# Start-up schedule with DMA transposes for the later rows, and deferred pooling arithmetic on the Vector engine

A Trainium2 kernel in raw Bass for eight cores, reviewed for correctness before it was run.

## The reference

~~~python
import math
import jax, jax.numpy as jnp
from jax import lax
import numpy as np
D_MODEL = 1024
BATCH = 4
SEQ = 4096
DEPTH = 1
N_META = 16
CONV_WIDTH = D_MODEL
CONV_KERNEL = 31
POOL_WIDTH = D_MODEL
POOL_WINDOWS = (2, 4, 8, 16)
N_POOL_GROUPS = len(POOL_WINDOWS)
POOL_GROUP_DIM = POOL_WIDTH // N_POOL_GROUPS
N_BRANCHES = 2
D_FF = int(math.ceil(8 * D_MODEL / 3 / 256) * 256)
D_IN = 2 * CONV_WIDTH + POOL_WIDTH + N_BRANCHES * D_MODEL
RMS_EPS = 1e-6
LN_EPS = 1e-5
kernel_name = "hybrid_conv_pool_gated_encoder_block"
def rms_norm(x, g):
    xf = x.astype(jnp.float32)
    y = xf * lax.rsqrt(jnp.mean(xf * xf, axis=-1, keepdims=True) + RMS_EPS)
    return (y * g.astype(jnp.float32)).astype(x.dtype)
def layer_norm(x, g, b):
    xf = x.astype(jnp.float32)
    mu = jnp.mean(xf, axis=-1, keepdims=True)
    xc = xf - mu
    var = jnp.mean(xc * xc, axis=-1, keepdims=True)
    y = xc * lax.rsqrt(var + LN_EPS)
    return (y * g.astype(jnp.float32) + b.astype(jnp.float32)).astype(x.dtype)
def conformer_conv(a_val, a_gate, w_dw, b_dw, ln_g, ln_b, w_conv_out):
    a = a_val * jax.nn.sigmoid(a_gate)
    pad = CONV_KERNEL // 2
    a = lax.conv_general_dilated(
        a, w_dw[:, None, :].astype(a.dtype),
        window_strides=(1,), padding=[(pad, pad)],
        dimension_numbers=("NWC", "WIO", "NWC"),
        feature_group_count=a.shape[-1]) + b_dw
    a = jax.nn.silu(layer_norm(a, ln_g, ln_b))
    return a @ w_conv_out
def multi_scale_pool(p, w_pool, pool_scale, w_pool_out):
    B, T, C = p.shape
    pf = p.astype(jnp.float32)
    cs = jnp.concatenate([jnp.zeros((B, 1, C), jnp.float32), jnp.cumsum(pf, axis=1)], axis=1)
    t = jnp.arange(T)
    outs = []
    for k, w in enumerate(POOL_WINDOWS):
        left = w // 2
        right = w - 1 - left
        lo = jnp.clip(t - left, 0, T)
        hi = jnp.clip(t + right + 1, 0, T)
        sl = slice(k * POOL_GROUP_DIM, (k + 1) * POOL_GROUP_DIM)
        csg = cs[..., sl]
        s = jnp.take(csg, hi, axis=1) - jnp.take(csg, lo, axis=1)
        cnt = (hi - lo).astype(jnp.float32)[None, :, None]
        outs.append(s / cnt - pf[..., sl])
    m = jnp.stack(outs, axis=2).astype(p.dtype)
    m = jnp.einsum("btgc,gcd->btgd", m, w_pool).reshape(B, T, C)
    return (m * pool_scale) @ w_pool_out
def setup_inputs(seed: int = 0) -> dict:
    key = jax.random.key(seed)
    ks = jax.random.split(key, 24)
    f32 = jnp.float32
    L, D = DEPTH, D_MODEL
    def nrm(k, shape, fan_in):
        return jax.random.normal(k, shape, f32) * (fan_in ** -0.5)
    def gain(k, shape):
        return 1.0 + 0.05 * jax.random.normal(k, shape, f32)
    return {
        "x": jax.random.normal(ks[0], (BATCH, SEQ, D), f32),
        "meta_tokens": jax.random.normal(ks[1], (N_META, D), f32),
        "g_mix": gain(ks[2], (L, D)),
        "w_in": nrm(ks[3], (L, D, D_IN), D),
        "b_gate": 0.02 * jax.random.normal(ks[4], (L, N_BRANCHES * D), f32),
        "w_dw": nrm(ks[5], (L, CONV_KERNEL, CONV_WIDTH), CONV_KERNEL),
        "b_dw": 0.02 * jax.random.normal(ks[6], (L, CONV_WIDTH), f32),
        "ln_g": gain(ks[7], (L, CONV_WIDTH)),
        "ln_b": 0.02 * jax.random.normal(ks[8], (L, CONV_WIDTH), f32),
        "w_conv_out": nrm(ks[9], (L, CONV_WIDTH, D), CONV_WIDTH),
        "w_pool": nrm(ks[10], (L, N_POOL_GROUPS, POOL_GROUP_DIM, POOL_GROUP_DIM), POOL_GROUP_DIM),
        "pool_scale": gain(ks[11], (L, POOL_WIDTH)),
        "w_pool_out": nrm(ks[12], (L, POOL_WIDTH, D), POOL_WIDTH),
        "w_o": nrm(ks[13], (L, D, D), D),
        "g_ffn": gain(ks[14], (L, D)),
        "w_ffn_gate": nrm(ks[15], (L, D, D_FF), D),
        "w_ffn_up": nrm(ks[16], (L, D, D_FF), D),
        "w_ffn_down": nrm(ks[17], (L, D_FF, D), D_FF),
        "g_final": gain(ks[18], (D,)),
    }
def reference(x, meta_tokens, g_mix, w_in, b_gate, w_dw, b_dw, ln_g, ln_b, w_conv_out,
              w_pool, pool_scale, w_pool_out, w_o, g_ffn, w_ffn_gate, w_ffn_up,
              w_ffn_down, g_final):
    B = x.shape[0]
    meta = jnp.broadcast_to(meta_tokens[None].astype(x.dtype), (B, N_META, D_MODEL))
    h = jnp.concatenate([meta, x], axis=1)
    c1 = CONV_WIDTH
    c2 = 2 * CONV_WIDTH
    c3 = c2 + POOL_WIDTH
    c4 = c3 + D_MODEL
    for l in range(DEPTH):
        u = rms_norm(h, g_mix[l])
        z = u @ w_in[l]
        gates = jax.nn.sigmoid(z[..., c3:] + b_gate[l])
        y_conv = conformer_conv(z[..., :c1], z[..., c1:c2], w_dw[l], b_dw[l],
                                ln_g[l], ln_b[l], w_conv_out[l])
        y_pool = multi_scale_pool(z[..., c2:c3], w_pool[l], pool_scale[l], w_pool_out[l])
        merged = gates[..., :D_MODEL] * y_conv + gates[..., D_MODEL:] * y_pool
        h = h + merged @ w_o[l]
        v = rms_norm(h, g_ffn[l])
        f = jax.nn.silu(v @ w_ffn_gate[l]) * (v @ w_ffn_up[l])
        h = h + f @ w_ffn_down[l]
    h = rms_norm(h, g_final)
    return h[:, N_META:, :]
~~~

## The kernel before

This version passed the check below.

~~~python
import numpy as np
import ml_dtypes
import concourse.bass as bass
import concourse.mybir as mybir
from concourse.bass_utils import run_bass_kernel_spmd
F32 = mybir.dt.float32
BF16 = mybir.dt.bfloat16
ALU = mybir.AluOpType
AF = mybir.ActivationFunctionType
D = 1024
KC = 8
SEQ = 4096
BATCH = 4
NMETA = 16
DFF = 2816
NFC = DFF // 128
NCORES = 8
TOK = 2048
TT = 1024
NT = TOK // TT
NB = TT // 512
HALO = 15
EXT = TT + 2 * HALO + 2
REPW = EXT - 3
EXTP = 1056
XROWS = TOK + EXT - TT
WINS = (2, 4, 8, 16)
RMS_EPS = 1e-6
LN_EPS = 1e-5
GRAN = 64
PSUM_G0 = 10_000_000
RING = 21
UNIT = 1024
PC_BGA, PC_BGB, PC_BDW, PC_LNG, PC_LNB, PC_PSC = 0, 8, 16, 24, 32, 40
PC_COLS = 48
P1_STEPS = ["v0", "v1", "p6", "v2", "p7", "c0", "v3", "c1", "w3", "p4", "v4", "c2", "p5", "v5", "c3", "w2",
            "p2", "v6", "c4", "v7", "c5", "p3", "w1", "p0", "c6", "w0", "p1", "c7"]
P2_STEPS = ["G0", "G1", "P0", "P1", "G2", "P2", "G3", "Y0.0", "Y1.0", "Y2.0", "Y0.1", "Y1.1", "Y2.1", "P3", "Y3.0", "Y3.1"]
for _c in range(4, KC):
    P2_STEPS += [f"G{_c}", f"P{_c}", f"Y{_c}.0", f"Y{_c}.1"]
START = """L3 B0 T0 I4 L4 A1 E0d B1 T1 I4 L5 A2 E1d B2 T2 L6 A3 B3 E2d T3 A4 W1 G00 E3d L7 A5 W1 B4 T4 H00 A6 E4a B5 T5
V00 C0 A7 W1 E5d G01 B6 T6 H01 A8 W1 E6a B7 T7 V01 G10 E7d B8 T8 W2 H10 E8d G02 H02 V10 G11 H11 V02 R0 V11
G12 H12 V12 S0""".split()
def unit_order():
    names = []
    for st in P1_STEPS:
        c = st[1:]
        if st[0] == "v":
            names += [f"val{c}", f"gate{c}"]
        elif st[0] == "p":
            names.append(f"pool{c}")
        elif st[0] == "c":
            names.append(f"cl{c}")
        elif st[0] == "w":
            names += [f"pr{2 * int(c)}", f"pr{2 * int(c) + 1}"]
    for st in P2_STEPS:
        c = st[1:].split(".")[0]
        if st[0] == "G":
            names += [f"gA{c}", f"gB{c}"]
        elif st[0] == "Y" and f"co{c}" not in names:
            names.append(f"co{c}")
    names += [f"wo{k}" for k in range(KC)]
    for f in range(NFC):
        names += [f"fg{f}", f"fu{f}"]
    names += [f"fd{h}_{t}" for h in range(2) for t in range(NFC // 2)]
    return names
UNITS = unit_order()
NU = len(UNITS)
class Prod:
    def __init__(self, sem, inc):
        self.sem = sem
        self.inc = inc
        self.count = 0
class Rec(Prod):
    def __init__(self, name, sem, is_pe=False):
        super().__init__(sem, 1)
        self.name = name
        self.is_pe = is_pe
        self.ops = []
        self.waited = {}
class Sched:
    def __init__(self, nc):
        self.nc = nc
        self.bases = {}
        self.lw = {}
        self.rd = {}
        self.gcache = {}
    def gran(self, ap):
        name = ap.tensor.name
        if name not in self.bases:
            return ()
        key = (name, ap.offset, tuple(ap.ap), str(ap.dtype))
        g = self.gcache.get(key)
        if g is not None:
            return g
        base = self.bases[name]
        esz = mybir.dt.size(ap.dtype)
        dims = [(int(s), int(c)) for (s, c) in list(ap.ap)[1:]]
        if not dims:
            dims = [(1, 1)]
        ls, lc = dims[-1]
        outer = dims[:-1]
        span = ((lc - 1) * abs(ls) + 1) * esz if ls != 0 else esz
        pitch, parts = int(ap.ap[0][0]), int(ap.ap[0][1])
        p0, free = (int(ap.offset) // pitch, int(ap.offset) % pitch) if pitch > 0 else (0, int(ap.offset))
        groups = range(p0 // 32, (p0 + parts - 1) // 32 + 1)
        offs = [free * esz]
        for (s, c) in outer:
            if s == 0 or c == 1:
                continue
            offs = [o + i * s * esz for o in offs for i in range(c)]
        gs = set()
        for o in offs:
            lo = (base + o)
            hi = lo + span
            gs.update(4 * t + q for t in range(lo // GRAN, (hi - 1) // GRAN + 1) for q in groups)
        g = frozenset(gs)
        self.gcache[key] = g
        return g
    def _deps(self, rg, wg, prod, val):
        deps = {}
        def upd(p, v):
            if deps.get(p, 0) < v:
                deps[p] = v
        lw, rd = self.lw, self.rd
        for g in rg:
            w = lw.get(g)
            if w is not None:
                upd(*w)
        for g in wg:
            w = lw.get(g)
            if w is not None:
                upd(*w)
            r = rd.get(g)
            if r:
                for p, v in r.items():
                    upd(p, v)
        for g in rg:
            r = rd.get(g)
            if r is None:
                rd[g] = {prod: val}
            else:
                r[prod] = val
        for g in wg:
            lw[g] = (prod, val)
            rd[g] = None
        return deps
    def _waits(self, rec, deps):
        for p, v in deps.items():
            if p is rec:
                if rec.is_pe:
                    continue
                assert v <= rec.count, "self-dependency on unsignaled op"
            if rec.waited.get(p, 0) >= v:
                continue
            rec.waited[p] = v
            rec.ops.append(("wait", p.sem, v))
    def _sets(self, reads, writes, xr, xw):
        rg = set(xr)
        for a in reads:
            rg.update(self.gran(a))
        wg = set(xw)
        for a in writes:
            wg.update(self.gran(a))
        return rg, wg
    def op(self, rec, fn, reads, writes, signal=True, xr=(), xw=()):
        rg, wg = self._sets(reads, writes, xr, xw)
        deps = self._deps(rg, wg, rec, rec.count + 1)
        self._waits(rec, deps)
        rec.ops.append(("ins", fn, signal))
        if signal:
            rec.count += 1
    def dma(self, rec, dsem, out_ap, in_ap, xr=(), xw=(), val=None):
        rg, wg = self._sets([in_ap], [out_ap], xr, xw)
        if val is None:
            val = dsem.count + 16
        deps = self._deps(rg, wg, dsem, val)
        self._waits(rec, deps)
        rec.ops.append(("dma", out_ap, in_ap, dsem.sem))
        dsem.count += 16
    def wait_prod(self, rec, prod):
        if prod.count > 0 and rec.waited.get(prod, 0) < prod.count:
            rec.waited[prod] = prod.count
            rec.ops.append(("wait", prod.sem, prod.count))
def replay(e, rec):
    for o in rec.ops:
        if o[0] == "wait":
            e.wait_ge(o[1], o[2])
        elif o[0] == "ins":
            r = o[1](e)
            if o[2]:
                r.then_inc(rec.sem, 1)
        else:
            e.dma_start(out=o[1], in_=o[2]).then_inc(o[3], 16)
def build_nc():
    nc = bass.Bass("TRN2", target_bir_lowering=False)
    S = Sched(nc)
    xe = nc.dram_tensor("xe", [XROWS, D], F32, kind="ExternalInput")
    wst = nc.dram_tensor("wst", [NU, 128, UNIT], F32, kind="ExternalInput")
    wp_d = nc.dram_tensor("wpt", [4, 128, 512], F32, kind="ExternalInput")
    pc_d = nc.dram_tensor("pc", [128, PC_COLS], F32, kind="ExternalInput")
    gb_d = nc.dram_tensor("gb", [128, 3 * D], F32, kind="ExternalInput")
    id_d = nc.dram_tensor("ident", [128, 128], BF16, kind="ExternalInput")
    ic_d = nc.dram_tensor("invc", [128, 32], F32, kind="ExternalInput")
    out_d = nc.dram_tensor("out", [TOK, D], F32, kind="ExternalOutput")
    base0 = (nc.sbuf_base + 63) // 64 * 64
    top = nc.sbuf_top
    def alloc_at(name, shape, dt, off):
        t = nc.alloc_sbuf_tensor_at(name, list(shape), dt, offset=off)
        S.bases[t.name] = off
        return t
    class Area:
        def __init__(self, start, end):
            self.cur = start
            self.end = end
        def get(self, name, shape, dt):
            size = int(np.prod(shape[1:])) * mybir.dt.size(dt)
            off = self.cur
            self.cur += (size + 63) // 64 * 64
            assert self.cur <= self.end, (name, self.cur, self.end)
            return alloc_at(name, shape, dt, off)
    fix = Area(base0, top)
    ring = [fix.get(f"wr{i}", [128, UNIT], BF16) for i in range(RING)]
    wpf = fix.get("wpf", [128, KC, D], BF16)
    uT = fix.get("uT", [128, KC, EXTP], BF16)
    gb = fix.get("gb_s", [128, 3, D], F32)
    pc = fix.get("pc_s", [128, PC_COLS], F32)
    ident = fix.get("ident_s", [128, 128], BF16)
    ones = fix.get("ones_s", [128, 128], F32)
    nhalf = fix.get("nhalf_s", [128, 16], F32)
    hsum = fix.get("hsum", [128, 16], F32)
    cA = fix.get("cA", [128, KC, 32], BF16)
    cP = fix.get("cP", [128, KC, 32], F32)
    lnst = fix.get("lnst", [128, 32], F32)
    invc = fix.get("invc_s", [128, 32], F32)
    NST = 6
    stats = fix.get("stats", [128, NST, 16], F32)
    tmp8 = fix.get("tmp8", [128, 16], F32)
    R0 = fix.cur
    NUB = 4
    ff = Area(R0, top)
    h1 = [ff.get(f"h1_{s}", [128, D], F32) for s in range(8)]
    vT = ff.get("vT", [128, KC, TT], BF16)
    f_start = ff.cur
    fT = ff.get("fT", [128, NFC, TT], BF16)
    f_end = ff.cur
    sgf = [ff.get(f"sgf{i}", [128, 512], F32) for i in range(2)]
    s_end = ff.cur
    xt = [ff.get(f"xt{i}", [128, D], F32) for i in range(3)]
    ub_start = ff.cur
    ub = [ff.get(f"ub{i}", [128, D], BF16) for i in range(NUB)]
    sqj = ff.get("sqj", [128, D], BF16)
    m0 = Area(R0, f_start)
    d_sb = m0.get("d_sb", [128, KC, NB, 512], F32)
    m2T = m0.get("m2T", [128, KC, TT], BF16)
    actT = alloc_at("actT", [128, KC, NB, 1024], BF16, R0)
    m1 = Area(f_start, f_end)
    aT = [m1.get(f"aT{i}", [128, EXTP], BF16) for i in range(3)]
    m1d = Area(ub_start, ub_start + NUB * 2048 + 2048)
    rep = [(m1 if i < 2 else m1d).get(f"rep{i}", [128, 4, EXTP], BF16) for i in range(3)]
    wpt = [m1.get(f"wpt{i}", [128, 512], F32) for i in range(2)]
    wps = [m1.get(f"wps{i}", [128, 512], BF16) for i in range(4)]
    s1 = m1.get("s1", [128, EXTP], F32)
    s2 = m1.get("s2", [128, EXTP], F32)
    psb = m1.get("psb", [128, EXTP], F32)
    m1b = Area(f_end, s_end)
    sg = [m1b.get(f"sg{i}", [128, 512], F32) for i in range(2)]
    m1c = Area(s_end, s_end + 12288)
    acc_s = m1c.get("acc_s", [128, NB, 512], F32)
    acc_q = m1c.get("acc_q", [128, NB, 512], F32)
    sq = [m1c.get(f"sq{i}", [128, 512], F32) for i in range(2)]
    m2 = Area(f_start, s_end)
    mergedT = m2.get("mergedT", [128, KC, TT], BF16)
    m2b = Area(ub_start, ub_start + NUB * 2048)
    sgA = [(m2 if i < 6 else m2b).get(f"sgA{i}", [128, 512], F32) for i in range(8)]
    sgB = [(m2 if i < 6 else m2b).get(f"sgB{i}", [128, 512], F32) for i in range(8)]
    tn = [m2.get(f"tn{i}", [128, 512], F32) for i in range(4)]
    psum = []
    for i in range(8):
        t = nc.alloc_psum_tensor(f"ps{i}", [128, 512], F32)
        S.bases[t.name] = PSUM_G0 * GRAN + i * 2048
        psum.append(t)
    psum_bf = [p.bitcast(BF16) for p in psum]
    bank = [0]
    def nb():
        b = bank[0]
        bank[0] = (b + 1) % 8
        return b
    def sem(name):
        return nc.alloc_semaphore(name)
    PE = Rec("pe", sem("s_pe"), is_pe=True)
    ACT = Rec("act", sem("s_act"))
    DVE = Rec("dve", sem("s_dve"))
    POOL = Rec("pool", sem("s_pool"))
    SP = Rec("sp", sem("s_sp"))
    gb_sem = [Prod(sem(f"d_gb{i}"), 16) for i in range(3)]
    tr_sem = [Prod(sem(f"d_tr{i}"), 16) for i in range(17)]
    wpt_sem = [Prod(sem(f"d_wpt{i}"), 16) for i in range(2)]
    cst = [Prod(sem(f"d_cst{i}"), 16) for i in range(3)]
    ring_sem = [Prod(sem(f"d_wr{i}"), 16) for i in range(RING)]
    xt_sem = [Prod(sem(f"d_xt{i}"), 16) for i in range(3)]
    xh_sem = [Prod(sem(f"d_xh{i}"), 16) for i in range(8)]
    out_sem = [Prod(sem(f"d_out{i}"), 16) for i in range(9)]
    rep_sem = [Prod(sem(f"d_rep{i}"), 16) for i in range(3)]
    def pcc(col, c):
        return pc[:, col + c:col + c + 1]
    seq = [n for i in range(NT) for n in range(NU) if i == 0 or not UNITS[n].startswith("pr")]
    wstate = {"next": 0, "li": 0, "freed": 0, "lead": 8}
    def load_next():
        li = wstate["next"]
        n = seq[li]
        S.dma(POOL, ring_sem[li % RING], ring[li % RING][:], wst.ap()[n])
        wstate["next"] = li + 1
    def prefetch(limit=None):
        end = min(len(seq), wstate["freed"] + RING)
        if limit is not None:
            end = min(end, wstate["next"] + limit)
        while wstate["next"] < end:
            load_next()
    def take(name):
        li = wstate["li"]
        assert UNITS[seq[li]] == name, (UNITS[seq[li]], name)
        assert li < wstate["next"], name
        wstate["li"] = li + 1
        return ring[li % RING]
    def rel(k=1):
        wstate["freed"] += k
        if wstate["lead"] < RING:
            S._waits(POOL, {PE: PE.count})
        room = wstate["li"] + wstate["lead"] - wstate["next"]
        if room > 0:
            prefetch(min(room, k + 1))
    stat_i = [0]
    def stat_slot():
        i = stat_i[0]
        stat_i[0] = (i + 1) % NST
        return stats[:, i, :]
    def mm(out, lhsT, rhs, start, stop, signal):
        S.op(PE, lambda e: e.matmul(out, lhsT=lhsT, rhs=rhs, start=start, stop=stop),
             [lhsT, rhs], [out], signal=signal)
    def mm8(bk, w, rhs_of, n, cc=0):
        for k in range(KC):
            mm(psum[bk][:, 0:n], w[:, k * 128:(k + 1) * 128], rhs_of(k), k == 0, k == KC - 1, k == KC - 1)
    def rms_rstd(src, n):
        st = stat_slot()
        ms, rs, me = st[0:n, 0:1], st[0:n, 1:2], st[0:n, 2:3]
        S.op(ACT, lambda e: e.activation(out=sqj[0:n, :], in_=src, func=AF.Square, scale=1.0 / 32.0, accum_out=ms),
             [src], [sqj[0:n, :], ms])
        S.op(DVE, lambda e: e.tensor_scalar(out=me, in0=ms, scalar1=RMS_EPS, scalar2=None, op0=ALU.add), [ms], [me])
        S.op(POOL, lambda e: e.tensor_tensor(out=rs, in0=me, in1=nhalf[0:n, 0:1], op=ALU.pow), [me, nhalf[0:n, 0:1]], [rs])
        return rs
    def norm_chain(src, n, gidx, q):
        norm_scale(src, n, gidx, q, rms_rstd(src, n))
    def norm_scale(src, n, gidx, q, rs):
        u = ub[q][0:n, :]
        g_ap = gb[0:n, gidx, :]
        S.op(DVE, lambda e: e.scalar_tensor_tensor(out=u, in0=src, scalar=rs, in1=g_ap, op0=ALU.mult, op1=ALU.mult),
             [src, rs, g_ap], [u])
    def transpose_mm(n, q):
        b = nb()
        pb = psum_bf[b]
        idn = ident[0:n, 0:n]
        for k in range(KC):
            o = pb[:, k * 128:k * 128 + n]
            i_ = ub[q][0:n, k * 128:(k + 1) * 128]
            S.op(PE, lambda e, o=o, i_=i_: e.transpose(out=o, in_=i_, identity=idn), [i_, idn], [o],
                 signal=(k == KC - 1))
        return b
    def transpose_evict(n, dstT, col0, b, eng=None):
        pb = psum_bf[b]
        src3 = pb[:].rearrange("p (k c) -> p k c", k=KC)[:, :, 0:n]
        dst3 = dstT[:, :, col0:col0 + n]
        if eng is DVE:
            S.op(DVE, lambda e: e.tensor_copy(out=dst3, in_=src3), [src3], [dst3])
        else:
            S.op(ACT, lambda e: e.activation(out=dst3, in_=src3, func=AF.Copy), [src3], [dst3])
    def xbar_transpose(rec, dsem, out_ap, in_ap):
        rg, wg = S._sets([in_ap], [out_ap], (), ())
        S._waits(rec, S._deps(rg, wg, dsem, dsem.count + 16))
        dsem.count += 16
        rec.ops.append(("ins", lambda e: e.dma_start_transpose(out_ap, in_ap).then_inc(dsem.sem, 16), False))
    def norm_transpose(n, dstT, col0, q, eng=None):
        transpose_evict(n, dstT, col0, transpose_mm(n, q), eng)
    TSUBS = [[(r, min(128, EXT - r)) for r in range(0, EXT, 128)], [(32 + r, 128) for r in range(0, TT, 128)]]
    SUBS = TSUBS[0]
    xbuf = {}
    def s0_load(i, idx):
        r, n = TSUBS[i][idx]
        row0 = i * TT + r
        if i == 0 and idx < 8:
            buf, sm = h1[idx], xh_sem[idx]
        else:
            buf, sm = xt[idx % 3], xt_sem[idx % 3]
        xbuf[(i, idx)] = buf
        S.dma(SP, sm, buf[0:n, :], xe.ap()[row0:row0 + n, :])
    def s0_chain(i, idx):
        r, n = TSUBS[i][idx]
        norm_chain(xbuf[(i, idx)][0:n, :], n, 0, idx % NUB)
    def s0_transpose(i, idx):
        r, n = TSUBS[i][idx]
        xbar_transpose(SP, tr_sem[idx], uT[:, :, r:r + n], ub[idx % NUB][0:n, :])
    TCOLS = [[(0, 352), (352, 352), (704, 352)], [(32, 512), (544, 512)]]
    ct = [0]
    def carry(o, i_):
        S.op(DVE, lambda e: e.tensor_copy(out=o, in_=i_), [i_], [o])
    vg_w = {}
    def half_mm(c, bi, w):
        if c not in vg_w:
            vg_w[c] = (take(f"val{c}"), take(f"gate{c}"))
        c0, n = TCOLS[ct[0]][bi]
        bk = nb()
        mm8(bk, vg_w[c][w], lambda k: uT[:, k, c0:c0 + n], n)
        return bk
    def vg_mm(c, bi):
        if bi == 0:
            vg_w.pop(c, None)
        bg = half_mm(c, bi, 1)
        return half_mm(c, bi, 0), bg
    def vg_evict(c, bi, banks):
        bv, bg = banks
        c0, n = TCOLS[ct[0]][bi]
        sgo = sg[bi % 2][:, 0:n]
        pgi, pvi = psum[bg][:, 0:n], psum[bv][:, 0:n]
        ao = aT[c % 3][:, c0:c0 + n]
        S.op(ACT, lambda e: e.activation(out=sgo, in_=pgi, func=AF.Tanh, scale=0.5), [pgi], [sgo])
        S.op(DVE, lambda e: e.scalar_tensor_tensor(out=ao, in0=sgo, scalar=1.0, in1=pvi, op0=ALU.add, op1=ALU.mult),
             [pvi, sgo], [ao])
    def vg_block(c, bi):
        vg_evict(c, bi, vg_mm(c, bi))
    def im2col(c):
        at = aT[c % 3]
        if ct[0] == 0:
            carry(cA[:, c, :], at[:, TT:EXT])
        else:
            carry(at[:, 0:EXT - TT], cA[:, c, :])
        st = c % 3
        tot = rep_sem[st].count + 16 * 16
        for s_ in range(4):
            for j in range(4):
                o = rep[st][32 * s_:32 * s_ + 32, j, 0:REPW]
                i_ = aT[c % 3][32 * j:32 * j + 32, s_:s_ + REPW]
                S.dma(SP, rep_sem[st], o, i_, val=tot)
    def vg_done(c):
        rel(2)
        im2col(c)
    def conv(c):
        st = c % 3
        bia = pcc(PC_BDW, c)
        cl = take(f"cl{c}")
        for b in range(NB):
            bc = nb()
            for q in range(8):
                for j in range(4):
                    o = psum[bc][32 * j:32 * j + 32, :]
                    lt = cl[:, (j * 8 + q) * 32:(j * 8 + q + 1) * 32]
                    r_ = rep[st][:, j, b * 512 + 4 * q:b * 512 + 4 * q + 512]
                    S.op(PE, lambda e, o=o, lt=lt, r_=r_, q=q, j=j: e.matmul(
                        o, lhsT=lt, rhs=r_, start=(q == 0), stop=(q == 7), tile_position=(0, 32 * j)),
                        [lt, r_], [o], signal=(q == 7 and j == 3))
            dso, pci = d_sb[:, c, b, :], psum[bc][:]
            S.op(ACT, lambda e, dso=dso, pci=pci: e.activation(out=dso, in_=pci, func=AF.Identity, bias=bia, scale=0.5),
                 [pci, bia], [dso])
            sqo = acc_q[:, b, :] if c == 0 else sq[b][:]
            S.op(ACT, lambda e, dso=dso, sqo=sqo: e.activation(out=sqo, in_=dso, func=AF.Square), [dso], [sqo])
            if c > 0:
                a_s, a_q = acc_s[:, b, :], acc_q[:, b, :]
                p_s = d_sb[:, 0, b, :] if c == 1 else a_s
                S.op(DVE, lambda e, a_s=a_s, p_s=p_s, dso=dso: e.tensor_tensor(out=a_s, in0=p_s, in1=dso, op=ALU.add),
                     [p_s, dso], [a_s])
                S.op(DVE, lambda e, a_q=a_q, sqo=sqo: e.tensor_tensor(out=a_q, in0=a_q, in1=sqo, op=ALU.add),
                     [a_q, sqo], [a_q])
        rel(1)
    def poolcols(i, c):
        wp = take(f"pool{c}")
        for (c0, n) in TCOLS[i]:
            bp = nb()
            mm8(bp, wp, lambda k: uT[:, k, c0:c0 + n], n)
            po, pi_ = psb[:, c0:c0 + n], psum[bp][:, 0:n]
            S.op(ACT, lambda e, po=po, pi_=pi_: e.activation(out=po, in_=pi_, func=AF.Copy), [pi_], [po])
        if i == 0:
            carry(cP[:, c, :], psb[:, TT:EXT])
        else:
            carry(psb[:, 0:EXT - TT], cP[:, c, :])
        rel(1)
        g = c // 2
        w = WINS[g]
        srcb, width = psb, EXT
        step, tgl = 1, 0
        while step < w:
            dstb = (s1, s2)[tgl]
            nw = width - step
            a0, a1, do = srcb[:, 0:nw], srcb[:, step:step + nw], dstb[:, 0:nw]
            S.op(DVE, lambda e, do=do, a0=a0, a1=a1: e.tensor_tensor(out=do, in0=a0, in1=a1, op=ALU.add), [a0, a1], [do])
            srcb, width = dstb, nw
            step *= 2
            tgl ^= 1
        off = HALO - w // 2
        Sw, pm = srcb[:, off:off + TT], psb[:, HALO:HALO + TT]
        mo = m2T[:, c, :]
        S.op(DVE, lambda e: e.scalar_tensor_tensor(out=mo, in0=Sw, scalar=1.0 / w, in1=pm, op0=ALU.mult, op1=ALU.subtract),
             [Sw, pm], [mo])
        if i == NT - 1:
            Sw8 = srcb[:, off + TT - 8:off + TT]
            ic8 = invc[:, g * 8:(g + 1) * 8]
            p8 = psb[:, HALO + TT - 8:HALO + TT]
            t8 = tmp8[:, 0:8]
            mo8 = m2T[:, c, TT - 8:TT]
            S.op(DVE, lambda e: e.tensor_tensor(out=t8, in0=Sw8, in1=ic8, op=ALU.mult), [Sw8, ic8], [t8])
            S.op(DVE, lambda e: e.tensor_tensor(out=mo8, in0=t8, in1=p8, op=ALU.subtract), [t8, p8], [mo8])
    def wp_load(g):
        S.dma(SP, wpt_sem[g % 2], wpt[g % 2][:], wp_d.ap()[g])
    def wp_scale(g):
        for k in range(2):
            so, si, sc = wps[g][:, k * 256:(k + 1) * 256], wpt[g % 2][:, k * 256:(k + 1) * 256], pcc(PC_PSC, 2 * g + k)
            S.op(DVE, lambda e, so=so, si=si, sc=sc: e.tensor_scalar(out=so, in0=si, scalar1=sc, scalar2=None, op0=ALU.mult),
                 [si, sc], [so])
    def wpool(g):
        rows = [take(f"pr{2 * g + k}") for k in range(2)]
        for cc in range(2):
            for h in range(2):
                bw = nb()
                for k in range(2):
                    mm(psum[bw][:], wps[g][:, k * 256 + cc * 128:k * 256 + cc * 128 + 128],
                       rows[k][:, h * 512:(h + 1) * 512], k == 0, k == 1, k == 1)
                wo_, wi = wpf[:, 2 * g + cc, h * 512:(h + 1) * 512], psum[bw][:]
                S.op(ACT, lambda e, wo_=wo_, wi=wi: e.activation(out=wo_, in_=wi, func=AF.Copy), [wi], [wo_])
        rel(2)
    def ln_sums(b):
        bk = nb()
        for w, acc in ((0, acc_s), (1, acc_q)):
            for j in range(4):
                o = psum[bk][:, w * 4 + j:w * 4 + j + 1]
                mm(o, acc[:, b, j * 128:j * 128 + 128], ones[:, 0:1], True, True, w == 1 and j == 3)
        mean4, msq4, rstd4 = (lnst[:, b * 16 + 4 * k:b * 16 + 4 * k + 4] for k in range(3))
        ps4, pq4 = psum[bk][:, 0:4], psum[bk][:, 4:8]
        S.op(DVE, lambda e: e.tensor_scalar(out=mean4, in0=ps4, scalar1=1.0 / D, scalar2=None, op0=ALU.mult), [ps4], [mean4])
        S.op(DVE, lambda e: e.tensor_tensor(out=msq4, in0=mean4, in1=mean4, op=ALU.mult), [mean4], [msq4])
        S.op(DVE, lambda e: e.scalar_tensor_tensor(out=msq4, in0=pq4, scalar=1.0 / D, in1=msq4, op0=ALU.mult, op1=ALU.subtract),
             [pq4, msq4], [msq4])
        S.op(DVE, lambda e: e.tensor_scalar(out=msq4, in0=msq4, scalar1=LN_EPS, scalar2=None, op0=ALU.add), [msq4], [msq4])
        S.op(POOL, lambda e: e.tensor_tensor(out=rstd4, in0=msq4, in1=nhalf[:, 0:4], op=ALU.pow), [msq4, nhalf[:]], [rstd4])
    def ln_spread(b, w):
        src = lnst[:, b * 16 + 8 * w:b * 16 + 8 * w + 4]
        dg = tn[w * 2 + b][:]
        o3 = dg.rearrange("p (j t) -> p j t", j=4)
        i0 = ident[:].unsqueeze(1).to_broadcast([128, 4, 128])
        i1 = src.unsqueeze(2).to_broadcast([128, 4, 128])
        S.op(DVE, lambda e: e.tensor_tensor(out=o3, in0=i0, in1=i1, op=ALU.mult), [ident[:], src], [dg])
    def ln_bcast(b, w):
        bm = nb()
        dg = tn[w * 2 + b][:]
        mm(psum[bm][:], ones[:], dg, True, True, True)
        dst, pmi = (acc_s, acc_q)[w][:, b, :], psum[bm][:]
        S.op(ACT, lambda e: e.activation(out=dst, in_=pmi, func=AF.Copy), [pmi], [dst])
    ti = [0]
    lnq = []
    def ln_chunk(c, b):
        mean, rstd = acc_s[:, b, :], acc_q[:, b, :]
        t = tn[ti[0] % 4][:]
        ti[0] += 1
        dso, ao = d_sb[:, c, b, :], actT[:, c, b, 0:512]
        lg, lb = pcc(PC_LNG, c), pcc(PC_LNB, c)
        S.op(DVE, lambda e: e.tensor_tensor(out=t, in0=dso, in1=mean, op=ALU.subtract), [dso, mean], [t])
        S.op(DVE, lambda e: e.tensor_tensor(out=t, in0=t, in1=rstd, op=ALU.mult), [t, rstd], [t])
        S.op(ACT, lambda e: e.activation(out=ao, in_=t, func=AF.Silu, bias=lb, scale=lg), [t, lg, lb], [ao])
    def ln_step():
        if lnq:
            c, b = lnq.pop(0)
            ln_chunk(c, b)
    ln_plan = {
        (0, 0): (lambda: ln_sums(0),),
        (0, 1): (lambda: ln_sums(1),),
        (0, 2): (lambda: ln_spread(0, 0), lambda: ln_spread(0, 1)),
        (0, 3): (lambda: ln_bcast(0, 0), lambda: ln_spread(1, 0), lambda: ln_spread(1, 1)),
        (1, 0): (lambda: ln_bcast(0, 1), lambda: lnq.extend((k, 0) for k in range(KC))),
        (1, 1): (lambda: ln_bcast(1, 0),),
        (1, 2): (lambda: ln_bcast(1, 1), lambda: lnq.extend((k, 1) for k in range(KC))),
    }
    def gates(c):
        wa, wb = take(f"gA{c}"), take(f"gB{c}")
        g = 0
        for b in range(NB):
            c0 = HALO + b * 512
            for w, dst, col in ((wa, sgA, PC_BGA), (wb, sgB, PC_BGB)):
                bk = nb()
                mm8(bk, w, lambda k: uT[:, k, c0:c0 + 512], 512)
                o, p_, bia = dst[(c % 4) * 2 + b][:], psum[bk][:], pcc(col, c)
                S.op(ACT, lambda e, o=o, p_=p_, bia=bia: e.activation(out=o, in_=p_, func=AF.Tanh, bias=bia, scale=0.5),
                     [p_, bia], [o])
                for fn in ln_plan.get((c, g), ()):
                    fn()
                ln_step()
                g += 1
        rel(2)
    def pool_out(c):
        for b in range(NB):
            bk = nb()
            for k in range(KC):
                mm(psum[bk][:], wpf[:, k, c * 128:(c + 1) * 128], m2T[:, k, b * 512:(b + 1) * 512], k == 0, k == KC - 1, k == KC - 1)
            t, p_ = sgB[(c % 4) * 2 + b][:], psum[bk][:]
            S.op(DVE, lambda e, t=t, p_=p_: e.scalar_tensor_tensor(out=t, in0=t, scalar=1.0, in1=p_, op0=ALU.add, op1=ALU.mult),
                 [p_, t], [t])
            ln_step()
    co_w = {}
    def conv_out(c, b):
        if b == 0:
            co_w[c] = take(f"co{c}")
        w = co_w[c]
        bk = nb()
        mm8(bk, w, lambda k: actT[:, k, b, 0:512], 512)
        ta, tb, p_ = sgA[(c % 4) * 2 + b][:], sgB[(c % 4) * 2 + b][:], psum[bk][:]
        mo = mergedT[:, c, b * 512:(b + 1) * 512]
        S.op(DVE, lambda e: e.scalar_tensor_tensor(out=ta, in0=ta, scalar=1.0, in1=p_, op0=ALU.add, op1=ALU.mult), [ta, p_], [ta])
        S.op(DVE, lambda e: e.tensor_tensor(out=mo, in0=ta, in1=tb, op=ALU.add), [ta, tb], [mo])
        ln_step()
    def xres_load(i, s):
        r0 = i * TT + HALO + s * 128
        S.dma(SP, xt_sem[s % 3], xt[s % 3][:], xe.ap()[r0:r0 + 128, :])
    def wo_tile(i, s, wos):
        for h in range(2):
            bo = nb()
            for k in range(KC):
                mm(psum[bo][:], mergedT[:, k, s * 128:(s + 1) * 128], wos[k][:, h * 512:(h + 1) * 512],
                   k == 0, k == KC - 1, k == KC - 1 or (h == 1 and s == 7))
            ho, xi, poi = h1[s][:, h * 512:(h + 1) * 512], xt[s % 3][:, h * 512:(h + 1) * 512], psum[bo][:]
            S.op(DVE, lambda e, ho=ho, xi=xi, poi=poi: e.scalar_tensor_tensor(out=ho, in0=poi, scalar=0.5, in1=xi,
                                                                              op0=ALU.mult, op1=ALU.add), [poi, xi], [ho])
        if s + 3 < 8:
            xres_load(i, s + 3)
    def v_transpose(s):
        xbar_transpose(SP, tr_sem[9 + s], vT[:, :, s * 128:(s + 1) * 128], ub[s % NUB][:])
    ff_w = {}
    fi = [0]
    def ffn(f, b):
        if b == 0:
            ff_w[f] = (take(f"fg{f}"), take(f"fu{f}"))
        wg, wu = ff_w[f]
        bg, bu = nb(), nb()
        mm8(bg, wg, lambda k: vT[:, k, b * 512:(b + 1) * 512], 512)
        mm8(bu, wu, lambda k: vT[:, k, b * 512:(b + 1) * 512], 512)
        so, pgi, pui = sgf[fi[0] % 2][:], psum[bg][:], psum[bu][:]
        fi[0] += 1
        fo = fT[:, f, b * 512:(b + 1) * 512]
        S.op(ACT, lambda e: e.activation(out=so, in_=pgi, func=AF.Silu), [pgi], [so])
        S.op(DVE, lambda e: e.tensor_tensor(out=fo, in0=pui, in1=so, op=ALU.mult), [pui, so], [fo])
        if b == NB - 1:
            rel(2)
    def down(i, h):
        wd = []
        for s in range(8):
            bd = nb()
            for jf in range(NFC):
                t, j = jf // 2, jf % 2
                if s == 0 and j == 0:
                    wd.append(take(f"fd{h}_{t}"))
                last_use = s == 7 and j == 1
                mm(psum[bd][:], fT[:, jf, s * 128:(s + 1) * 128], wd[t][:, j * 512:(j + 1) * 512],
                   jf == 0, jf == NFC - 1, jf == NFC - 1 or last_use)
                if last_use and h == 0:
                    rel(1)
            ho, pdi = h1[s][:, h * 512:(h + 1) * 512], psum[bd][:]
            S.op(DVE, lambda e, ho=ho, pdi=pdi: e.tensor_tensor(out=ho, in0=pdi, in1=ho, op=ALU.add), [pdi, ho], [ho])
            sh = hsum[:, 2 * s + h:2 * s + h + 1]
            S.op(ACT, lambda e, ho=ho, sh=sh: e.activation(out=sqj[:, 0:512], in_=ho, func=AF.Square, scale=1.0 / 32.0,
                                                           accum_out=sh), [ho], [sqj[:, 0:512], sh])
            if h == 1:
                st = stat_slot()
                me, rs = st[:, 0:1], st[:, 1:2]
                s0_, s1_ = hsum[:, 2 * s:2 * s + 1], hsum[:, 2 * s + 1:2 * s + 2]
                S.op(DVE, lambda e, me=me, s0_=s0_, s1_=s1_: e.scalar_tensor_tensor(
                    out=me, in0=s0_, scalar=RMS_EPS, in1=s1_, op0=ALU.add, op1=ALU.add), [s0_, s1_], [me])
                S.op(POOL, lambda e, me=me, rs=rs: e.tensor_tensor(out=rs, in0=me, in1=nhalf[:, 0:1], op=ALU.pow),
                     [me, nhalf[:, 0:1]], [rs])
                r0 = i * TT + s * 128
                parts = 2 if (s == 7 and i == NT - 1) else 1
                w_ = D // parts
                for p_ in range(parts):
                    hs, gf = h1[s][:, p_ * w_:(p_ + 1) * w_], gb[:, 2, p_ * w_:(p_ + 1) * w_]
                    S.op(DVE, lambda e, hs=hs, rs=rs, gf=gf: e.scalar_tensor_tensor(out=hs, in0=hs, scalar=rs, in1=gf,
                                                                                    op0=ALU.mult, op1=ALU.mult), [hs, rs, gf], [hs])
                    S.dma((ACT, SP)[p_], (out_sem[s], out_sem[8])[p_], out_d.ap()[r0:r0 + 128, p_ * w_:(p_ + 1) * w_], hs)
        if h == 1:
            rel(NFC // 2)
    def run_p1(i, steps):
        for st in steps:
            k = int(st[1:])
            if st[0] == "v":
                for bi in range(len(TCOLS[i])):
                    vg_block(k, bi)
                vg_done(k)
            elif st[0] == "p":
                poolcols(i, k)
            elif st[0] == "c":
                conv(k)
            elif i == 0:
                wpool(k)
    zt = alloc_at("zt", [128, 512], BF16, f_start)
    grow = alloc_at("grow", [1, D], F32, f_start + 1024)
    g_sem = Prod(sem("d_grow"), 16)
    S.dma(SP, g_sem, grow[:], gb_d.ap()[0:1, 0:D])
    s0_load(0, 0)
    S.dma(SP, cst[0], ident[:], id_d.ap())
    s0_load(0, 1)
    s0_load(0, 2)
    s0_load(0, 8)
    S.op(POOL, lambda e: e.memset(zt[:], 0.0), [], [zt[:]])
    S.op(POOL, lambda e: e.memset(nhalf[:], -0.5), [], [nhalf[:]])
    S.op(POOL, lambda e: e.memset(ones[:], 1.0), [], [ones[:]])
    warm_i, warm_o = nhalf[:, 0:1], stats[:, 0, 3:4]
    S.op(ACT, lambda e: e.activation(out=warm_o, in_=warm_i, func=AF.Silu), [warm_i], [warm_o])
    S.wait_prod(POOL, xh_sem[0])
    prefetch(2)
    def idle_mm(k):
        b_ = nb()
        for j in range(k):
            mm(psum[b_][:], zt[:, 0:128], zt[:], True, True, j == k - 1)
    rs0 = {}
    def row_a(k):
        r, n = SUBS[k]
        rs0[k] = rms_rstd(xbuf[(0, k)][0:n, :], n)
    def row_b(k):
        r, n = SUBS[k]
        norm_scale(xbuf[(0, k)][0:n, :], n, 0, k % NUB, rs0[k])
    tb = {}
    def row_t(k):
        tb[k] = transpose_mm(SUBS[k][1], k % NUB)
    def row_e(k, eng):
        r, n = SUBS[k]
        transpose_evict(n, uT, r, tb[k], eng)
    idle_mm(2)
    gbp = []
    for h in range(2):
        b_ = nb()
        g_i, g_p = grow[:, h * 512:(h + 1) * 512], psum[b_][:]
        mm(g_p, ones[0:1, :], g_i, True, True, True)
        gbp.append(g_p)
    for h in range(2):
        g_p, g_o = gbp[h], gb[:, 0, h * 512:(h + 1) * 512]
        S.op(DVE, lambda e, g_o=g_o, g_p=g_p: e.tensor_copy(out=g_o, in_=g_p), [g_p], [g_o])
        if h == 0:
            row_a(0)
    vb = {}
    for st in START:
        k = int(st[1])
        if st[0] == "L":
            S.wait_prod(SP, xh_sem[k - 3])
            s0_load(0, k)
        elif st[0] == "C":
            S.dma(SP, cst[1], pc[:], pc_d.ap())
            wp_load(3)
            wp_load(2)
        elif st[0] == "S":
            wp_scale(3)
            wp_scale(2)
            wp_load(1)
            wp_load(0)
        elif st[0] == "W":
            prefetch(k)
        elif st[0] == "G":
            vb[st] = half_mm(k, int(st[2]), 1)
        elif st[0] == "H":
            vb[st] = half_mm(k, int(st[2]), 0)
        elif st[0] == "V":
            vg_evict(k, int(st[2]), (vb["H" + st[1:]], vb["G" + st[1:]]))
        elif st[0] == "I":
            idle_mm(int(st[1:]))
        elif st[0] == "R":
            im2col(k)
        elif st[0] == "E":
            row_e(k, DVE if st[2] == "d" else ACT)
        else:
            {"A": row_a, "B": row_b, "T": row_t}[st[0]](k)
    for i in range(NT):
        ct[0] = i
        if i == 0:
            rel(2)
            im2col(1)
            rel(2)
        else:
            run_p1(i, P1_STEPS[:2])
        for st in P1_STEPS[2:]:
            run_p1(i, [st])
            if i == 0 and st == "c0":
                wp_scale(1)
                wp_scale(0)
            if i == 0 and st == "c3":
                wstate["lead"] = RING
        if i == 0:
            S.dma(SP, cst[2], invc[:], ic_d.ap())
            S.dma(SP, gb_sem[1], gb[:, 1, :], gb_d.ap()[:, D:2 * D])
            S.dma(SP, gb_sem[2], gb[:, 2, :], gb_d.ap()[:, 2 * D:3 * D])
        if i == 0:
            hb = pc[:, PC_BGA:PC_BGA + 16]
            S.op(DVE, lambda e: e.tensor_scalar(out=hb, in0=hb, scalar1=0.5, scalar2=None, op0=ALU.mult), [hb], [hb])
        for st in P2_STEPS:
            c = int(st[1])
            if st[0] == "G":
                gates(c)
            elif st[0] == "P":
                pool_out(c)
            else:
                conv_out(c, int(st[3]))
                if st[3] == "1":
                    rel(1)
            if st == "Y2.1":
                for s in range(3):
                    xres_load(i, s)
        assert not lnq
        wos = [take(f"wo{k}") for k in range(KC)]
        prs = None
        for s in range(8):
            wo_tile(i, s, wos)
            if s >= 1:
                norm_scale(h1[s - 1][:], 128, 1, (s - 1) % NUB, prs)
            prs = rms_rstd(h1[s][:], 128)
            if 1 <= s <= 6:
                v_transpose(s - 1)
        norm_scale(h1[7][:], 128, 1, 7 % NUB, prs)
        rel(8)
        ffn(0, 0)
        norm_transpose(128, vT, 6 * 128, 6 % NUB)
        ffn(1, 0)
        norm_transpose(128, vT, 7 * 128, 7 % NUB)
        ffn(2, 0)
        ffn(0, 1)
        ffn(1, 1)
        ffn(2, 1)
        nxt = i + 1 < NT
        if nxt:
            carry(uT[:, :, 0:EXT - TT], uT[:, :, TT:EXT])
            s0_load(i + 1, 0)
            s0_load(i + 1, 1)
            s0_load(i + 1, 2)
            s0_chain(i + 1, 0)
        for f in range(3, NFC):
            ffn(f, 0)
            ffn(f, 1)
            idx = (f - 3) // 2
            if nxt and f % 2 == 0 and idx < 8:
                if idx + 1 < 8:
                    s0_chain(i + 1, idx + 1)
                s0_transpose(i + 1, idx)
                if idx + 3 < 8:
                    s0_load(i + 1, idx + 3)
        down(i, 0)
        down(i, 1)
    for q in range(9):
        S.wait_prod(ACT, out_sem[q])
    with nc.Block() as block:
        @block.tensor
        def _(e):
            replay(e, PE)
        @block.scalar
        def _(e):
            replay(e, ACT)
        @block.vector
        def _(e):
            replay(e, DVE)
        @block.gpsimd
        def _(e):
            replay(e, POOL)
        @block.sync
        def _(e):
            replay(e, SP)
    return nc
def _weight_units(inputs):
    f32 = np.float32
    def sl(w, c0):
        return np.asarray(w, f32)[0][:, c0:c0 + 128].reshape(KC, 128, 128).transpose(1, 0, 2).reshape(128, UNIT)
    where = {"val": ("w_in", 0), "gate": ("w_in", D), "pool": ("w_in", 2 * D), "gA": ("w_in", 3 * D), "gB": ("w_in", 4 * D),
             "co": ("w_conv_out", 0), "fg": ("w_ffn_gate", 0), "fu": ("w_ffn_up", 0)}
    wst = np.zeros((NU, 128, UNIT), f32)
    wdw = np.asarray(inputs["w_dw"], f32)[0]
    wpad = np.concatenate([wdw, np.zeros((1, D), f32)], 0).reshape(8, 4, KC, 4, 32)
    for n, name in enumerate(UNITS):
        key = name.rstrip("0123456789")
        if name.startswith("fd"):
            h, t = (int(v) for v in name[2:].split("_"))
            rows = np.asarray(inputs["w_ffn_down"], f32)[0][256 * t:256 * t + 256, 512 * h:512 * h + 512]
            wst[n] = rows.reshape(2, 128, 512).transpose(1, 0, 2).reshape(128, UNIT)
            continue
        idx = int(name[len(key):])
        if key == "cl":
            blk = wpad[:, :, idx]
            for s_ in range(4):
                for ch in range(32):
                    wst[n].reshape(128, 4, 8, 32)[32 * s_ + ch, :, :, ch] = blk[:, s_, :, ch].T
        elif key == "pr":
            wst[n] = np.asarray(inputs["w_pool_out"], f32)[0][128 * idx:128 * idx + 128]
        elif key == "wo":
            wst[n] = np.asarray(inputs["w_o"], f32)[0][128 * idx:128 * idx + 128]
        else:
            w, c0 = where[key]
            wst[n] = sl(inputs[w], c0 + 128 * idx)
    return wst
def _host_inputs(inputs):
    f32 = np.float32
    x = np.asarray(inputs["x"], f32)
    meta = np.asarray(inputs["meta_tokens"], f32)
    def fm(v):
        return np.ascontiguousarray(np.asarray(v, f32).reshape(KC, 128).T)
    pc = np.zeros((128, PC_COLS), f32)
    bg = np.asarray(inputs["b_gate"], f32)[0]
    pc[:, PC_BGA:PC_BGA + 8] = fm(bg[:D])
    pc[:, PC_BGB:PC_BGB + 8] = fm(bg[D:])
    pc[:, PC_BDW:PC_BDW + 8] = fm(inputs["b_dw"][0])
    pc[:, PC_LNG:PC_LNG + 8] = fm(inputs["ln_g"][0])
    pc[:, PC_LNB:PC_LNB + 8] = fm(inputs["ln_b"][0])
    pc[:, PC_PSC:PC_PSC + 8] = fm(inputs["pool_scale"][0])
    gb = np.stack([np.asarray(inputs["g_mix"], f32)[0], np.asarray(inputs["g_ffn"], f32)[0],
                   np.asarray(inputs["g_final"], f32)], 0).reshape(1, 3 * D)
    gb = np.ascontiguousarray(np.broadcast_to(gb, (128, 3 * D)))
    ident = np.eye(128, dtype=ml_dtypes.bfloat16)
    T = SEQ + NMETA
    wpt = np.asarray(inputs["w_pool"], f32)[0].transpose(0, 2, 1).reshape(4, 2, 128, 256).transpose(0, 2, 1, 3).reshape(4, 128, 512)
    shared = {"wst": _weight_units(inputs), "wpt": np.ascontiguousarray(wpt), "pc": pc, "gb": gb, "ident": ident,}
    maps = []
    for core in range(NCORES):
        b, half = core // 2, core % 2
        xe = np.zeros((XROWS, D), f32)
        if half == 0:
            xe[0:HALO] = meta[NMETA - HALO:NMETA]
            xe[HALO:] = x[b, 0:TOK + HALO + 2]
        else:
            xe[0:HALO + TOK] = x[b, TOK - HALO:SEQ]
        invc = np.zeros((128, 32), f32)
        for g, w in enumerate(WINS):
            left = w // 2
            right = w - 1 - left
            for jj in range(8):
                if half == 0:
                    cnt = w
                else:
                    t = T - 8 + jj
                    cnt = min(t + right + 1, T) - max(t - left, 0)
                invc[:, g * 8 + jj] = 1.0 / cnt
        m = dict(shared)
        m["xe"] = xe
        m["invc"] = invc
        maps.append(m)
    return maps
_NC_CACHE = {}
def kernel(**inputs):
    maps = _host_inputs(inputs)
    if "nc" not in _NC_CACHE:
        _NC_CACHE["nc"] = build_nc()
    nc = _NC_CACHE["nc"]
    res = run_bass_kernel_spmd(nc, maps, core_ids=list(range(NCORES)))
    out = np.empty((BATCH, SEQ, D), np.float32)
    for core in range(NCORES):
        b, half = core // 2, core % 2
        out[b, half * TOK:(half + 1) * TOK] = res.results[core]["out"]
    return out
~~~

## The change

The start-up list is reordered so that the first three row tiles still go through TensorE transposes, while rows 3 to 8 are transposed by DMA on the SP queue. This frees TensorE and PSUM for the first value and gate matmuls and interleaves channels 0 and 1. The window sums of `poolcols` are put in a queue instead of being issued at once. They are then let out one or two at a time behind the gating evictions and convolution accumulations, so that long DVE chains no longer delay work that TensorE waits for.

~~~diff
--- before.py
+++ after.py
@@ -37,11 +37,10 @@
             "p2", "v6", "c4", "v7", "c5", "p3", "w1", "p0", "c6", "w0", "p1", "c7"]
 P2_STEPS = ["G0", "G1", "P0", "P1", "G2", "P2", "G3", "Y0.0", "Y1.0", "Y2.0", "Y0.1", "Y1.1", "Y2.1", "P3", "Y3.0", "Y3.1"]
 for _c in range(4, KC):
     P2_STEPS += [f"G{_c}", f"P{_c}", f"Y{_c}.0", f"Y{_c}.1"]
-START = """L3 B0 T0 I4 L4 A1 E0d B1 T1 I4 L5 A2 E1d B2 T2 L6 A3 B3 E2d T3 A4 W1 G00 E3d L7 A5 W1 B4 T4 H00 A6 E4a B5 T5
-V00 C0 A7 W1 E5d G01 B6 T6 H01 A8 W1 E6a B7 T7 V01 G10 E7d B8 T8 W2 H10 E8d G02 H02 V10 G11 H11 V02 R0 V11
-G12 H12 V12 S0""".split()
+START = """L3 B0 T0 I4 L4 A1 E0d B1 T1 I4 L5 A2 E1d B2 T2 L6 A3 W1 E2d B3 X3 G00 A4 W1 H00 I4 B4 L7 X4 A5 B5 X5 V00 G10 A6 B6
+X6 H10 I4 A7 W1 B7 X7 V10 G01 A8 W1 B8 X8 H01 C0 G11 H11 V01 W1 G02 H02 V11 V02 R0 G12 H12 V12 S0""".split()
 def unit_order():
     names = []
     for st in P1_STEPS:
         c = st[1:]
@@ -402,8 +401,14 @@
     TCOLS = [[(0, 352), (352, 352), (704, 352)], [(32, 512), (544, 512)]]
     ct = [0]
     def carry(o, i_):
         S.op(DVE, lambda e: e.tensor_copy(out=o, in_=i_), [i_], [o])
+    pq = []
+    def later(*args):
+        pq.append(lambda: S.op(DVE, *args))
+    def pop(k=1):
+        for _ in range(min(k, len(pq))):
+            pq.pop(0)()
     vg_w = {}
     def half_mm(c, bi, w):
         if c not in vg_w:
             vg_w[c] = (take(f"val{c}"), take(f"gate{c}"))
@@ -424,8 +429,9 @@
         ao = aT[c % 3][:, c0:c0 + n]
         S.op(ACT, lambda e: e.activation(out=sgo, in_=pgi, func=AF.Tanh, scale=0.5), [pgi], [sgo])
         S.op(DVE, lambda e: e.scalar_tensor_tensor(out=ao, in0=sgo, scalar=1.0, in1=pvi, op0=ALU.add, op1=ALU.mult),
              [pvi, sgo], [ao])
+        pop(1 + ct[0])
     def vg_block(c, bi):
         vg_evict(c, bi, vg_mm(c, bi))
     def im2col(c):
         at = aT[c % 3]
@@ -468,10 +474,12 @@
                 S.op(DVE, lambda e, a_s=a_s, p_s=p_s, dso=dso: e.tensor_tensor(out=a_s, in0=p_s, in1=dso, op=ALU.add),
                      [p_s, dso], [a_s])
                 S.op(DVE, lambda e, a_q=a_q, sqo=sqo: e.tensor_tensor(out=a_q, in0=a_q, in1=sqo, op=ALU.add),
                      [a_q, sqo], [a_q])
+            pop()
         rel(1)
     def poolcols(i, c):
+        pop(len(pq))
         wp = take(f"pool{c}")
         for (c0, n) in TCOLS[i]:
             bp = nb()
             mm8(bp, wp, lambda k: uT[:, k, c0:c0 + n], n)
@@ -489,25 +497,25 @@
         while step < w:
             dstb = (s1, s2)[tgl]
             nw = width - step
             a0, a1, do = srcb[:, 0:nw], srcb[:, step:step + nw], dstb[:, 0:nw]
-            S.op(DVE, lambda e, do=do, a0=a0, a1=a1: e.tensor_tensor(out=do, in0=a0, in1=a1, op=ALU.add), [a0, a1], [do])
+            later(lambda e, do=do, a0=a0, a1=a1: e.tensor_tensor(out=do, in0=a0, in1=a1, op=ALU.add), [a0, a1], [do])
             srcb, width = dstb, nw
             step *= 2
             tgl ^= 1
         off = HALO - w // 2
         Sw, pm = srcb[:, off:off + TT], psb[:, HALO:HALO + TT]
         mo = m2T[:, c, :]
-        S.op(DVE, lambda e: e.scalar_tensor_tensor(out=mo, in0=Sw, scalar=1.0 / w, in1=pm, op0=ALU.mult, op1=ALU.subtract),
+        later(lambda e: e.scalar_tensor_tensor(out=mo, in0=Sw, scalar=1.0 / w, in1=pm, op0=ALU.mult, op1=ALU.subtract),
              [Sw, pm], [mo])
         if i == NT - 1:
             Sw8 = srcb[:, off + TT - 8:off + TT]
             ic8 = invc[:, g * 8:(g + 1) * 8]
             p8 = psb[:, HALO + TT - 8:HALO + TT]
             t8 = tmp8[:, 0:8]
             mo8 = m2T[:, c, TT - 8:TT]
-            S.op(DVE, lambda e: e.tensor_tensor(out=t8, in0=Sw8, in1=ic8, op=ALU.mult), [Sw8, ic8], [t8])
-            S.op(DVE, lambda e: e.tensor_tensor(out=mo8, in0=t8, in1=p8, op=ALU.subtract), [t8, p8], [mo8])
+            later(lambda e: e.tensor_tensor(out=t8, in0=Sw8, in1=ic8, op=ALU.mult), [Sw8, ic8], [t8])
+            later(lambda e: e.tensor_tensor(out=mo8, in0=t8, in1=p8, op=ALU.subtract), [t8, p8], [mo8])
     def wp_load(g):
         S.dma(SP, wpt_sem[g % 2], wpt[g % 2][:], wp_d.ap()[g])
     def wp_scale(g):
         for k in range(2):
@@ -761,8 +769,11 @@
         elif st[0] == "H":
             vb[st] = half_mm(k, int(st[2]), 0)
         elif st[0] == "V":
             vg_evict(k, int(st[2]), (vb["H" + st[1:]], vb["G" + st[1:]]))
+        elif st[0] == "X":
+            r, n = SUBS[k]
+            xbar_transpose(SP, tr_sem[k], uT[:, :, r:r + n], ub[k % NUB][0:n, :])
         elif st[0] == "I":
             idle_mm(int(st[1:]))
         elif st[0] == "R":
             im2col(k)
@@ -784,8 +795,9 @@
                 wp_scale(1)
                 wp_scale(0)
             if i == 0 and st == "c3":
                 wstate["lead"] = RING
+        pop(len(pq))
         if i == 0:
             S.dma(SP, cst[2], invc[:], ic_d.ap())
             S.dma(SP, gb_sem[1], gb[:, 1, :], gb_d.ap()[:, D:2 * D])
             S.dma(SP, gb_sem[2], gb[:, 2, :], gb_d.ap()[:, 2 * D:3 * D])
~~~

## The check

The check is the build for the chip, then a run in the instruction-level simulator with its race detector on. The run must end, and the outputs must be finite and agree with the reference within bounds. The ways it can end:

A. it passes
B. a data race: two accesses to the same memory (SBUF, PSUM or DRAM) that nothing orders, a PSUM bank conflict among them
C. a semaphore race: a wait that different increments can meet, or an increment or clear that is not ordered with a wait and can change what the wait sees
D. deadlock or hang: instructions wait on each other for ever, whether the build finds the cycle, the simulator stops, or the run times out
E. NaN or inf turns up in an output or on the way
F. wrong values: finite, but they differ from the reference by more than the check allows
G. a read of memory that was never written or still holds another tile's data, or an access out of bounds
H. the build refuses the kernel: no space, an operand or instruction that the hardware rules do not allow, or a check of the builder such as low-precision accumulation
I. the chip stops the program with an error

## The review, before the run

**Deferred pooling operations.** `later` stores the arguments, and `S.op(DVE, ...)` runs at the pop, so waits are computed at the real position in DVE order.
- The danger is a producer or consumer recorded between queueing and pop. `psb`, `s1`, `s2` and `tmp8` are touched only in `poolcols`, which starts with `pop(len(pq))`. The next ACT writes of `psb` therefore come after every queued reader and get a WAR wait.
- `cP` is carried at once, not queued.
- `m2T` is first read in `pool_out`, after the `pop(len(pq))` that closes the P1 loop. The same drain precedes the P2 tiles (`sgB`, `tn`) that lie over `psb` and `s1`.
- Closures use locals of one `poolcols` call or default arguments. Chained sums stay in FIFO order, with DVE self-waits.
- `invc` is read only in trip 1 and is loaded after P1 of trip 0.

**PSUM banks in START.** `nb()` hands out these banks:
- Opening idle 0, gain broadcast 1 and 2, T0 3, I4 4, T1 5, I4 6, T2 7.
- G00 0, H00 1, I4 2, G10 3, H10 4, I4 5.
- G01 6, H01 7, G11 0, H11 1, G02 2, H02 3, G12 4, H12 5.

V00 is recorded before bank 0 comes round again, V10 before bank 3, V01 before bank 6, and V11 and V02 before theirs. E0d, E1d and E2d precede any reuse of banks 3, 5 and 7. No bank is overwritten before its eviction.

**uT coverage.** Block 0 needs columns 0–351, which are rows 0–2, all evicted before G00. Block 1 (352–703) needs rows 2–5, and X5 precedes G01. Block 2 (704–1055) needs rows 5–8, and X8 precedes G02. TensorE waits on each `tr_sem` through the tracker.

**ub slots.** B7 rewrites `ub[3]` after X3, and B8 rewrites `ub[0]` after X4. `xbar_transpose` records the read under `dsem`, so DVE waits for 16. `rep[2]` over `ub` is also tracked, and SP waits for the remaining transposes.

**tr_sem counts.** Slots 3–7 now reach 32, the second 16 coming from `s0_transpose` in the next token tile. That DMA waits for PE reads of `uT` and DVE writes of `ub`, both later than the waits for 16. Slot 8 is used once. All transposes remain on SP, so there is one transposing stream.

**Weight ring.** `prefetch(2)` plus two W1 gives 4 loads before G10 takes units 2 and 3. START ends with 7 loaded instead of 8. The two following `rel(2)` calls load 3 and then 2, reaching 12 as before, so `take("pool6")` at index 4 is safe.

**Idle matmuls over zt.** `zt` covers the first 1024 bytes at `f_start`, as does `aT[0]`. The I4 after H10 runs after V00 has overwritten 704 of them. It reads finite bf16 values plus remaining zeros into a discarded bank. PE waits for V00, and V01 waits for PE. Nothing is unwritten or unordered.

**im2col.** R0 follows V00, V01 and V02. `im2col(1)` follows V12.

**Deadlock.** Every wait names work recorded earlier, or the signalled end of a PE group already recorded. L7 waits only for load 4.

**Numerics.** The bf16 transpose is an exact move, and the pooling arithmetic is unchanged.

**Least trusted place.** X8 is a new shape: `ub[0][0:32, :]` into `uT[:, :, 1024:1056]`. Earlier DMA transposes all had 128 rows. The Trainium skill's DMA page (DMA: Bandwidth & Descriptors) asks for a 2-byte dtype, a partition count that is a multiple of 16 and 32-byte alignment. Here there are 32 rows of bf16, 1024 columns, a `uT` row pitch of 2112 bytes (66 × 32) and a column offset of 2048 bytes. All hold. An unseen builder rule is the only remaining doubt.

Chances: A 0.88, B 0.03, C 0.01, D 0.01, E 0.01, F 0.02, G 0.01, H 0.03, I 0.00.

Forecast: A

## The result

The version read memory that it had not written, or went out of bounds.

~~~text
RuntimeError: Attempt to read data for sbuf tensor zt_143 (id: 106) accessed memory that's potentially conflicting with
  - aT0_101 (line 208, 
~~~

## The repair

A later version passed the same check. Against the failing version:

~~~diff
--- before.py
+++ after.py
@@ -702,7 +702,7 @@
                 conv(k)
             elif i == 0:
                 wpool(k)
-    zt = alloc_at("zt", [128, 512], BF16, f_start)
+    zt = alloc_at("zt", [128, 512], BF16, R0 + 32768)
     grow = alloc_at("grow", [1, D], F32, f_start + 1024)
     g_sem = Prod(sem("d_grow"), 16)
     S.dma(SP, g_sem, grow[:], gb_d.ap()[0:1, 0:D])
~~~

## Why

**Two tensors on the same bytes.** `zt = alloc_at("zt", [128, 512], BF16, f_start)` covers bytes 0 to 1023 from `f_start` on every partition. `m1 = Area(f_start, f_end)` allocates `aT` first, so `aT[0]` also starts at `f_start` and covers 2112 bytes (1056 bf16 columns). With a single memset of `zt`, the sharing passes this check only while every idle matmul, which reads `zt[:, 0:128]` and `zt[:]`, comes before the first write of `aT[0]`.

**Order before the change.** The old `START` had two `I4` steps, after `T0` and after `T1`. `V00`, the first writer of `aT[0]`, came far later. No idle matmul followed it, and that version passed.

**Order after the change.** The new `START` has four `I4` steps: after `T0`, `T1`, `H00` and `H10`. The relevant stretch is `H00 I4 B4 L7 X4 A5 B5 X5 V00 G10 A6 B6 X6 H10 I4`. The third `I4` still precedes `V00`; the fourth follows it.

`V00` runs `vg_evict(0, 0, ...)`, which writes `aT[c % 3][:, c0:c0 + n]` with `c0, n = 0, 352`, so bytes 0 to 703 of the shared range. The fourth `I4` then reads `zt` again. Its stationary operand (bytes 0 to 255) lies wholly in those bytes. Its moving operand (bytes 0 to 1023) holds 704 bytes of them. The simulator refuses to read `zt` where `aT0` has since been written, and its message names `zt_143` as the tensor read and `aT0_101` as the conflict.

**Not a race.** Both tensors are entered in `S.bases` by address, so PE waits for the DVE write and the later `V01` waits for PE. The read is ordered; it simply finds another tensor's data.

**The repair.** The only changed line puts `zt` at `R0 + 32768`. `h1` takes 8 × 4096 = 32768 bytes from `R0`, and so does `d_sb`. The new place is therefore the start of `m2T` and of `vT`, namely the first half of `m2T[:, 0, :]`. `START` writes neither. `m2T[:, 0, :]` is first written by the deferred operations of `p0`, late in `P1_STEPS`, and `vT` later still. All calls of `idle_mm` come before that.

This cures the fault: the idle matmuls read only the zeros that the memset wrote. It does not hide it from the check. It also removes the false dependency between the fourth `I4` and the writes of `aT[0]`.

**Unrelated lines.** The `later`/`pop` queue, the `X` steps and the new `W` counts stayed as they were in the repaired version, which passed, and none of them touches the 1024 bytes at `f_start`, so they do not cause this failure.

**Not settled.** The message is cut off, so it does not state which read raised it. The count above leaves only the fourth `I4`, because no other read of `zt` follows a write of `aT[0]`. Moving that step ahead of `V00` should also clear the check (not run).

## On a chip

By the code no wrong output should follow on a chip. The read is ordered by semaphores, and its product goes to a bank that nothing reads before the next group there (`H12`). That group opens with `start=True`, which by the Trainium skill's page "PSUM — Partial Sum Buffer" overwrites the columns it writes, and `V12` reads no others. So the checker's objection concerns ownership of the bytes; no chip run is shown.

## The review in hindsight

The review found the exact place and dismissed it: "The I4 after H10 runs after V00 has overwritten 704 of them. It reads finite bf16 values plus remaining zeros into a discarded bank." The overlap, the order and the byte count are all right.

The wrong step is to stop at "Nothing is unwritten or unordered." The sentence is true, but stopping there assumed that initialised bytes and a semaphore order are all the check asks of a read. Outcome G also covers memory that still holds another tile's data, and that is what the paragraph had just described: a read through `zt` of bytes last written through `aT[0]`. That the product is discarded answers a question about values, not about ownership.

The code gave a further hint before any run. In the version before the change every `I` step precedes `V00`, and the new list breaks that order.

G received 0.01, and the least trust went to X8, which passed unchanged in the repaired version. The bank walk, `uT` coverage, ring counts and deferred-operation reasoning show no flaw.

## What to carry to other kernels

When a schedule list is reordered, list every tensor placed by hand over another one and check that its reads still come before the first write through the other name, or after the bytes read have been written again through its own name. Include scratch and warm-up operands whose results are thrown away: this check judges the read, not the use of the result. Dependency tracking by address makes such a read ordered, but it does not make it a read of the right tensor. When choosing a home for a scratch operand that is written only once, check that every other owner of the range is first written after the last scratch read, and that this write waits for that read.
